# A change to a kernel

A Trainium2 kernel in raw Bass. Each change is traced through the code before it is run; then its result is given, and at the end why.

## The inputs

From the reference program:

~~~python
D_MODEL = 1024
BATCH = 1
SEQ = 512
DEPTH = 2
DEC_BATCH = 8
DEC_SEQ = 1
PAST_LEN = 256
PAGE_SIZE = 128
HEAD_DIM = 64
N_HEADS_A = D_MODEL // HEAD_DIM
N_HEADS_B = D_MODEL // HEAD_DIM
N_KV_B = N_HEADS_B // 4
DILATED = ((128, 1), (512, 4), (2048, 16))
N_DIL = len(DILATED)
BLOCK = 128
ROT_DIM = HEAD_DIM // 4
ROPE_THETA = 500000.0
N_GROUPS = 4
EXPERTS_PER_GROUP = 8
N_EXPERTS = N_GROUPS * EXPERTS_PER_GROUP
TOP_K = 2
D_EXPERT = D_MODEL // 4
N_A_LAYERS = DEPTH // 2
N_B_LAYERS = DEPTH - N_A_LAYERS
SB_BIAS_MIN = 2.0
SB_BIAS_MAX = 8.0
RMS_EPS = 1e-6
NEG_INF = -1e30
kernel_name = "yoco_stickbreak_dilated_hmoe_step"
~~~

The reference program's inputs, by name, type and shape:

~~~text
x_prompt: float32 [1, 512, 1024]
x_sample: float32 [8, 1, 1024]
cache_kv_a: float32 [1, 20, 128, 2, 16, 64]
cache_kv_b1: float32 [8, 128, 2, 4, 64]
cache_kv_b2: float32 [8, 256, 2, 4, 64]
cache_kv_b3: float32 [8, 256, 2, 4, 64]
page_table: int32 [8, 2]
g_attn: float32 [2, 1024]
g_ffn: float32 [2, 1024]
w_qkv_a: float32 [1, 1024, 3072]
w_o_a: float32 [1, 1024, 1024]
sb_bias: float32 [1, 16]
g_kv: float32 [1024]
w_kv_b: float32 [1024, 1536]
k_norm_b: float32 [3, 64]
w_q_b: float32 [1, 1024, 3072]
q_norm_b: float32 [1, 3, 64]
w_o_b: float32 [1, 1024, 1024]
w_router_group: float32 [2, 1024, 4]
b_router_group: float32 [2, 4]
w_router_expert: float32 [2, 1024, 32]
b_router_expert: float32 [2, 32]
w_gate: float32 [2, 32, 1024, 256]
w_up: float32 [2, 32, 1024, 256]
w_down: float32 [2, 32, 256, 1024]
~~~

## The kernel

This version passes the check below. Parts that the changes do not touch are left out, as marked.

~~~python
from contextlib import ExitStack, contextmanager
import numpy as np
import concourse.bass as bass
from concourse import mybir
F32 = mybir.dt.float32
I32 = mybir.dt.int32
ALU = mybir.AluOpType
ACT = mybir.ActivationFunctionType
AX_X = mybir.AxisListType.X
ds = bass.ds
D = 1024
SEQ, DEC = 512, 8
TOK = SEQ + DEC
HALF = TOK // 2
TILES = [(t, 128) for t in range(SEQ // 128)] + [(SEQ // 128, DEC)]
NT = len(TILES)
KT = D // 128
HD = 64
NH = D // HD
NPAIR = NH // 2
PAST, PAGE = 256, 128
NCH = PAST // PAGE
SCALE = HD ** -0.5
EPS = 1e-6
NEG = -1e30
NKV = NH // 4
NDIL = 3
KQ = 5 * HD
NG, NE, EPG = 4, 32, 8
# ... lines 30 to 33 left out
QSLOTS = 3
WSLOTS = 4
CONST = {}
# ... lines 37 to 43 left out
S1ROWS = PAST // 4 + 1 + PAST // 16 + 1 + 1
# ... lines 45 to 47 left out
        lo, hi = CONST[name]
# ... lines 49 to 57 left out
    half = HD // 8
# ... lines 59 to 90 left out
        self.sem, self.total, self.n, self.base = sem, 0, 0, 0
# ... lines 92 to 106 left out
def flat(ap):
    return ap.rearrange("p a b -> p (a b)")
def build(nc, a, outs):
    (y_prompt, y_sample, a_prompt, a_sample, b1p, b1s, b2p, b2s, b3p, b3s) = outs
    kv_out = ((b1p, b1s, 128), (b2p, b2s, SEQ), (b3p, b3s, SEQ))
# ... lines 112 to 116 left out
    q_rows = nc.dram_tensor("q_rows", [NDIL, DEC, NKV, 4 * HD], F32, kind="Internal").ap()
    with ExitStack() as ctx:
        def sb(name, shape, dt=F32, to=ctx):
            return to.enter_context(nc.sbuf_tensor(name, shape, dt))
        live, ended = [[]], []
        def sem(name):
            live[-1].append(nc.alloc_semaphore(name=name))
            return live[-1][-1]
# ... lines 125 to 133 left out
        ps = ctx.enter_context(nc.psum_tensor("ps", [128, 8 * 512], F32))
        def bank(b, n=1):
            return ps[:, 512 * b:512 * (b + n)]
# ... lines 137 to 141 left out
        ident, ones = C("ident"), C("ones")
        s_act, s_dve, s_pool = sem("act_steps"), sem("dve_steps"), sem("pool_steps")
        act_do, dve_do, pool_do = Steps(s_act), Steps(s_dve), Steps(s_pool)
# ... lines 145 to 150 left out
        class Norm:
            count = 0
            def __init__(self, gains):
# ... lines 154 to 156 left out
                self.s_g, self.s_ms, self.s_rstd = (nc.alloc_semaphore(name=f"{n}{self.k}") for n in
# ... lines 158 to 161 left out
            def square(self, act, t, junk):
                rows = TILES[t][1]
                if t:
                    act.wait_ge(self.s_ms, t)
                elif self.k:
                    act.wait_ge(last_norm[0].s_rstd, NT)
                nc.scalar.activation(junk[0:rows, :], x[0:rows, t, :], ACT.Square, scale=D ** -0.5,
                                     accum_out=ss[0:rows, t:t + 1]).then_inc(self.s_ms, 1)
# ... lines 170 to 180 left out
        def turn_normed(norm, outs_T, keep, prefetch):
            k, gains, s_g, s_rstd = norm.k, norm.gains, norm.s_g, norm.s_rstd
            s_xn, s_tp, s_ev = (sem(f"{n}{k}") for n in ("xn_ready", "xn_turned", "xnT_ready"))
            with ExitStack() as ph, nc.Block() as block:
# ... lines 185 to 193 left out
                def _(act):
                    for n, (t, rows, gi) in enumerate(units):
                        act.wait_ge(s_tp, n + 1)
                        src = bank(2 * (n % 2), 2).rearrange("p (k m) -> p k m", k=KT)
# ... lines 198 to 210 left out
                def _(pe):
                    for n, (t, rows, gi) in enumerate(units):
# ... lines 213 to 215 left out
                        dst = bank(2 * (n % 2), 2).rearrange("p (k m) -> p k m", k=KT)
# ... lines 217 to 221 left out
        with ExitStack() as ph, nc.Block() as block:
            junk = sb("junk0", [128, D], to=ph)
            @block.sync
            def _(sp):
                for t, rows in TILES:
                    src = a["x_prompt"][0, 128 * t:128 * t + 128, :] if t < 4 else a["x_sample"][:, 0, :]
# ... lines 228 to 244 left out
        class OutProjection:
# ... lines 246 to 253 left out
            def product(self, pe, turn, i, at=6):
                t, n = i // 2, i % 2
                k, pairs = 2 * (NT - 1) * turn + i, self.turns[turn]
                if i == 0:
                    pe.wait_ge(self.s_in[turn], 16 * len(pairs))
                if k >= 2:
                    pe.wait_ge(self.s_added, k - 1)
                for m in pairs:
                    last = nc.tensor.matmul(bank(at + n)[0:TILES[t][1], :], oT[:, m, 128 * t:128 * t + TILES[t][1]], self.w[m][:, 512 * n:512 * n + 512],
                                            start=(m == pairs[0]), stop=(m == pairs[-1]))
                last.then_inc(self.s_done, 1)
            def add(self, dve, turn, i, at=6):
                t, n = i // 2, i % 2
                dve.wait_ge(self.s_done, 2 * (NT - 1) * turn + i + 1)
                xh = x[0:TILES[t][1], t, 512 * n:512 * n + 512]
                nc.vector.tensor_tensor(xh, xh, bank(at + n)[0:TILES[t][1], :], ALU.add).then_inc(self.s_added, 1)
# ... lines 270 to 294 left out
        with ExitStack() as ph, nc.Block() as block:
            qkvT = sb("qkvT", [128, 3, TOK], to=ph)
            kv_tok = sb("kv_tok", [128, 2, NT, 128], to=ph)
            bias = sb("bias", [128, NH], to=ph)
# ... lines 299 to 308 left out
            kpast, qb = [vres[:, i, :] for i in range(3)], [vres[:, 3 + i, :] for i in range(QSLOTS)]
            qrow = vres[0:DEC, 5, :]
            prod = gain_row2
# ... lines 312 to 318 left out
            s_bias, s_pt, s_idx = sem("bias_in"), sem("pages_in"), sem("row_index_ready")
# ... lines 320 to 326 left out
            s_wq, s_qp, s_qc, s_qt, s_qr, s_qst = (sem(n) for n in ("wq_in", "sq_parts_done", "sq_parts_copied", "sq_summed",
                                                                    "sq_rows", "sq_stored"))
            s_qin = [sem(f"sq_in{i}") for i in range(QSLOTS)]
            s_z, s_e, s_zz, s_xp, s_lg, s_so, s_ct, s_lw, s_wt, s_pv, s_fin = (
                sem(n) for n in ("sz_done", "sprod_done", "sz_ready", "sexp_ready", "slog_ready", "ssoftplus", "stails", "slogw",
                                 "sweights", "spv_done", "so_ready"))
            s_ohd, s_oha, s_ot, s_op, s_od, s_oa, s_os = (
# ... lines 334 to 337 left out
            def units_in(n, part):
                lo, hi = (3 * n, 3 * n + 1) if part == 0 else (3 * n + 1, 3 * n + 3)
                return [u for u in range(lo, hi) if u < len(units)]
            @block.sync
            def _(sp):
# ... lines 343 to 351 left out
                queries = {0: (0, 1, 2), 1: (3,), 2: (4,), 3: (5, 6), 4: (7,)}
# ... lines 353 to 381 left out
            def _(pe):
                def project(m, n):
# ... lines 384 to 388 left out
                    half = SEQ // 2 if m == 0 else HALF
# ... lines 390 to 426 left out
                for n in range(NPAIR):
# ... lines 428 to 446 left out
                    else:
# ... lines 448 to 462 left out
                        nc.tensor.matmul(tails[:, 128:256], C("tri"), sps[:, 128:256], start=True, stop=True,
                                         skip_group_check=True).then_inc(s_ct, 1)
                    pe.wait_ge(s_aev, 2 * n + 2)
                    for c in range(4):
                        for x2 in range(2):
                            lo, hi = max(128 * c, 256 * x2), 256 * x2 + 256
# ... lines 469 to 521 left out
            def _(act):
                act_do.on(act)
                def proj_copy(m, n, h):
                    act.wait_ge(s_proj, 6 * n + 2 * m + h + 1)
                    half = SEQ // 2 if m == 0 else HALF
# ... lines 527 to 560 left out
                def square(t):
                    act.wait_ge(out_a.s_added, out_a.added(t))
                    norm.square(act, t, junk)
# ... lines 564 to 674 left out
            def _(pool):
# ... lines 676 to 678 left out
                def past(u, kind):
                    dst, signal = (vres[:, u, :], s_vres) if kind else (kpast[u % 3], s_k[u % 3])
# ... lines 681 to 715 left out
        def moe(layer, norm):
# ... lines 717 to 732 left out
            with ExitStack() as ph, nc.Block() as block:
# ... lines 734 to 772 left out
                s_st = [lsem(f"xn_stored{t}") for t in range(NT)]
# ... lines 774 to 875 left out
                def _(pe):
                    def turn_xn(t, rows):
# ... lines 878 to 880 left out
                        dst = bank(2 * (t % 2), 2).rearrange("p (k m) -> p k m", k=KT)
# ... lines 882 to 899 left out
                    nc.tensor.matmul(ranks[:, 0:(NT - 1) * NE], C("strict"), flat(oh[:, 2, 0:NT - 1]), start=True, stop=False,
                                     skip_group_check=True)
                    nc.tensor.matmul(ranks[:, NE:(NT - 1) * NE], ones, flat(run[:, 0:NT - 2]), start=False, stop=True,
                                     skip_group_check=True)
                    late = ranks[:, (NT - 1) * NE:NT * NE]
# ... lines 905 to 962 left out
                def _(act):
                    for t, rows in TILES:
# ... lines 965 to 967 left out
                        src = bank(2 * (t % 2), 2).rearrange("p (k m) -> p k m", k=KT)
# ... lines 969 to 1002 left out
                def _(dve):
# ... lines 1004 to 1058 left out
                    for k in range(2):
                        c = slice(NT * k, NT * k + NT)
                        V.tensor_tensor(at[:, c, :], C("iota64").unsqueeze(1).to_broadcast([128, NT, CAP]),
                                        place[:, c].unsqueeze(2).to_broadcast([128, NT, CAP]), ALU.is_equal).then_inc(s_at, 1)
# ... lines 1063 to 1091 left out
                    def over_places():
# ... lines 1093 to 1112 left out
                        V.tensor_tensor(at[:, :, :], C("iota64").unsqueeze(1).to_broadcast([128, 2 * NT, CAP]),
                                        place[:, :].unsqueeze(2).to_broadcast([128, 2 * NT, CAP]), ALU.is_equal).then_inc(o_at, 1)
# ... lines 1115 to 1131 left out
                    with further_blocks(dve, over_places) as (m, _):
                        dve.wait_ge(o_free, m + 1)
                        V.tensor_copy(oidx[:, :].unsqueeze(2), otab[:, :, ds(m, 1)]).then_inc(o_row, 1)
# ... lines 1135 to 1141 left out
                def _(pool):
                    PAIRS = NE // 2
                    def rows_of(table, n, i):
                        return bass.IndirectOffsetOnAxis(ap=table[:, n, i:i + 1], axis=0)
                    def gather(v):
                        if v >= 2:
                            pool.wait_ge(s_xt, 2 * (v - 1))
                        pool.indirect_dma_start(out=xs[v % 2][:, :], out_offset=None, in_=xn_rows, in_offset=rows_of(idx, 0, v),
                                                bounds_check=TOK - 1, oob_is_err=False).then_inc(s_xs[v % 2], 16)
                    def scatter(v):
                        for q in range(2):
                            pool.wait_ge(s_ye[q], 2 * v + 3)
                        pool.indirect_dma_start(out=y_rows, out_offset=rows_of(idx, 1, v), in_=ysb[v % 2][:, :], in_offset=None,
                                                bounds_check=2 * TOK - 1, oob_is_err=False).then_inc(s_yo[v % 2], 16)
# ... lines 1156 to 1161 left out
                    pool.wait_ge(s_cleared, 16 * (-(-2 * TOK // 128)))
                    pool.wait_ge(s_xz, 2)
                    for t in range(NT):
                        pool.wait_ge(s_st[t], 16)
# ... lines 1166 to 1174 left out
                    with further_blocks(pool, lambda: all_stored(pool), count) as (m, _):
# ... lines 1176 to 1179 left out
                        pool.indirect_dma_start(out=xs[0][0:CAP, :], out_offset=None, in_=xn_rows,
                                                in_offset=bass.IndirectOffsetOnAxis(ap=oidx[:, 0:1], axis=0),
                                                bounds_check=TOK - 1, oob_is_err=False).then_inc(o_xs, 16)
# ... lines 1183 to 1185 left out
                        pool.indirect_dma_start(out=y_rows, out_offset=bass.IndirectOffsetOnAxis(ap=oidx[:, 1:2], axis=0),
                                                in_=ysb[0][0:CAP, :], in_offset=None,
                                                bounds_check=2 * TOK - 1, oob_is_err=False).then_inc(o_yo, 16)
# ... lines 1189 to 1194 left out
            with ExitStack() as ph, nc.Block() as block:
# ... lines 1196 to 1202 left out
                def _(sp):
                    rows_back(sp, 0)
                    for t, rows in TILES:
                        sp.wait_ge(s_cb, 2 * t + 2)
                        dst = y_prompt[0, 128 * t:128 * t + 128, :] if t < 4 else y_sample[:, 0, :]
                        sp.dma_start(dst, x[0:rows, t, :]).then_inc(s_out, 16)
# ... lines 1209 to 1224 left out
        def layer_b(norm, next_norm):
            UW = HD + KQ
            STEPS, STEP0 = (4, 2, 2), (0, 4, 6)
            NSTEP, NPART, NCHUNK = sum(STEPS), 8, NT + 1
            wB = sb("wB", [128, NDIL, KT, UW], to=phB)
            w_kv = a["w_kv_b"].rearrange("(p t) n -> p t n", t=KT)
            w_q = a["w_q_b"][0].rearrange("(p t) n -> p t n", t=KT)
# ... lines 1232 to 1240 stand in the diff
                      arena[:, 4096:6144].rearrange("p (h b k) -> p h b k", h=4, b=4),
                      arena[:, 6144:8192].rearrange("p (h b k) -> p h b k", h=4, b=4)]
                pT = arena[:, 8192:10240].rearrange("p (i n) -> p i n", i=2)
                tok = sb("tok", [128, NDIL, NT, UW], to=ph)
                vo = sb("vo", [128, 2, NDIL, 4, HD], to=ph)
                qT = sb("qT", [128, 2, SEQ], to=ph)
                kT = sb("kT", [128, SEQ], to=ph)
                part = sb("part", [128, UW], to=ph)
                mx = sb("mx", [128, NDIL, 4, 4], to=ph)
                mo = sb("mo", [128, 2, 4, 4], to=ph)
                mres = sb("mres", [128, 4, 4], to=ph)
# ... lines 1252 to 1261 stand in the diff
                s_w, s_kvo = ([sem(f"b_{n}{g}") for g in range(NDIL)] for n in ("w_in", "kv_stored"))
                s_cb, s_xt, s_xc, s_gc, s_gn, s_gain, s_rso, s_rsi, s_ws, s_proj, s_ev, s_rope, s_kk = (
                    sem("b_" + n) for n in ("y_added", "x_turned", "xT_ready", "weight_gains_in", "head_gains_in", "gain_ready",
                                            "rstd_out", "rstd_by_residue", "weights_scaled", "proj_done", "proj_copied", "rope_done",
                                            "k_doubled"))
                s_tb, s_tbc, s_qk, s_sev, s_m0, s_mr, s_mo, s_mi, s_nr, s_nn, s_ex, s_tp, s_pta, s_ptd, s_pv, s_oc = (
                    sem("b_" + n) for n in ("qk_turned", "qk_copied", "scores_done", "scores_read", "near_max", "far_max", "max_out",
                                            "max_in", "far_max_ready", "near_max_ready", "exp_ready", "p_turned", "p_copied_act",
                                            "p_copied_dve", "pv_done", "o_read"))
                def kv_cols(j, g, which):
                    return ds(g * 512 + which * 256 + j * HD, HD)
                def rows_back(eng, k, some=TILES):
                    for t, rows in some:
                        r0 = TOK * k + 128 * t
# ... lines 1276 to 1281 left out
                def _(sp):
# ... lines 1283 to 1290 left out
                    def store_kv(j, g):
                        sp.wait_ge(s_rope, 3 * j + g + 1)
                        out_p, out_s, rows = kv_out[g]
                        for which, src in ((1, vo[:, j % 2, g]), (0, tok[:, g, 0:4, HD:2 * HD])):
                            dst = out_p[0, :, which, j, :]
                            if g:
                                sp.dma_start(dst.rearrange("(i r) e -> i r e", r=4), src).then_inc(s_kvo[g], 16)
                            else:
                                sp.dma_start(dst, src[:, 3, :]).then_inc(s_kvo[g], 16)
                        for which, c in ((1, 0), (0, HD)):
                            sp.dma_start(out_s[:, 0, which, j, :], tok[0:DEC, g, 4, c:c + HD]).then_inc(s_kvo[g], 16)
                        sp.dma_start(q_rows[g, :, j, :], tok[0:DEC, g, 4, 2 * HD:]).then_inc(s_kvo[g], 16)
                    def near_max(j):
                        sp.wait_ge(s_m0, j + 1)
                        sp.dma_start(m_rows[0].rearrange("(t p) h -> p t h", p=128), mx[:, 0]).then_inc(s_mo, 16)
                        sp.wait_ge(s_mo, 32 * j + 16)
                        sp.dma_start(mo[:, 0], m_rows[0].rearrange("(i r) h -> i r h", r=4)).then_inc(s_mi, 16)
                    def far_max(j):
                        sp.wait_ge(s_mr, j + 1)
# ... lines 1310 to 1315 stand in the diff
                    rows_back(sp, 0, TILES[1:])
                    sp.dma_start(gn[:, 0], a["k_norm_b"].partition_broadcast(128)).then_inc(s_gn, 16)
                    sp.dma_start(gn[:, 1], a["q_norm_b"][0].partition_broadcast(128)).then_inc(s_gn, 16)
                    load_unit(0, 1)
                    load_unit(0, 2)
                    sp.wait_ge(norm.s_rstd, NT)
# ... lines 1322 to 1326 left out
                    for j in range(NKV):
                        store_kv(j, 0)
                        store_kv(j, 1)
                        near_max(j)
                        if j < NKV - 1:
                            next_weights(j + 1, 2)
# ... lines 1333 to 1339 stand in the diff
                            next_weights(j + 2, 1)
                        elif j == NKV - 2:
                            for g in range(2):
                                sp.wait_ge(s_proj, NCHUNK * (3 * (NKV - 1) + g) + NT)
                                out_b.load(sp, 0, range(3 * g, 3 * g + 3))
                    for g in range(NDIL):
                        sp.wait_ge(s_kvo[g], 80 * NKV)
                @block.tensor
                def _(pe):
                    def turn_x(t, rows):
# ... lines 1350 to 1352 left out
                        dst = bank(2 + 2 * (t % 3), 2).rearrange("p (k m) -> p k m", k=KT)
                        for kt in range(KT):
                            last = nc.tensor.transpose(dst[:, kt, 0:rows], x[0:rows, t, kt:D:KT], ident[0:rows, 0:rows])
# ... lines 1356 to 1393 left out
                    def scores(j, g, s):
                        step = NSTEP * j + STEP0[g] + s
                        if s == 0:
                            pe.wait_ge(s_tbc, 3 * (3 * j + g) + 3)
                        if step:
                            pe.wait_ge(s_sev, step)
# ... lines 1400 to 1402 left out
                        pair, half = (s // 2, s % 2) if g == 0 else (s, 0)
                        def product(h, b, kb, o, width):
                            r = slice(64 * h, 64 * h + 64)
                            return nc.tensor.matmul(bank(4 + h)[:, o:o + width], qT[r, pair, 128 * b:128 * b + 128],
                                                    kT[r, 128 * kb:128 * kb + width], start=True, stop=True)
# ... lines 1408 to 1435 left out
                    def weigh(j, i):
# ... lines 1437 to 1442 left out
                        for n, (g, b, lo, o) in enumerate(blocks):
                            cols = slice(b, SEQ, 4) if g else slice(128 * b, 128 * b + 128)
                            v = vo[:, j % 2, g, b if g or lo else b - 1, :]
                            for out, held in ((bank(2), v), (bank(3), ones[:, 0:HD])):
                                for h in range(2):
                                    last = nc.tensor.matmul(out[64 * h:64 * h + 64, cols], held, pT[:, q % 2, 512 * h + 128 * o:512 * h + 128 * o + 128],
                                                            start=(s == 0 and n == 0), stop=(s == 3 and n == len(blocks) - 1),
                                                            skip_group_check=True)
                        last.then_inc(s_pv, 1)
# ... lines 1452 to 1462 left out
                    for j in range(NKV):
                        def ahead(u, c):
# ... lines 1465 to 1468 left out
                            elif (u, c) in GIVEN:
                                i = GIVEN[u, c]
                                if i == 0:
                                    pe.wait_ge(s_ev, NCHUNK * NDIL * NKV)
# ... lines 1473 to 1529 left out
                def _(act):
                    rows_back(act, 1)
                    for t, rows in TILES:
                        act.wait_ge(s_xt, t + 1)
                        src = bank(2 + 2 * (t % 3), 2).rearrange("p (k m) -> p k m", k=KT)
                        nc.scalar.activation(xT[:, :, 128 * t:128 * t + rows], src[:, :, 0:rows], ACT.Copy).then_inc(s_xc, 1)
                        norm.square(act, t, junk)
                    def turned(j, g):
# ... lines 1538 to 1554 left out
                    def p_copy(j, i):
# ... lines 1556 to 1559 left out
                        lo = 128 if i % 4 == 2 else 0
# ... lines 1561 to 1570 left out
                def _(dve):
# ... lines 1572 to 1581 left out
                    def scale(j, g):
# ... lines 1583 to 1586 left out
                    def evict(j, g, c):
# ... lines 1588 to 1591 left out
                        if c == 0:
                            if n == 1:
                                dve.wait_ge(s_rsi, 16)
                            if j:
                                dve.wait_ge(s_kvo[g], 80 * j)
                                dve.wait_ge(s_tb, 3 * (n - NDIL) + 3)
                            if j >= 2:
                                dve.wait_ge(s_pv, NPART * (j - 1))
# ... lines 1600 to 1607 left out
                    def soft(j, g, s, done=None):
                        step = NSTEP * j + STEP0[g] + s
                        dve.wait_ge(s_qk, step + 1)
                        if step == NSTEP * j and j:
                            dve.wait_ge(s_tp, 2 * NPART * j)
                        pair, half = (s // 2, s % 2) if g == 0 else (s, 0)
                        if g:
                            dst = sc[g][:, 2 * pair:2 * pair + 2]
# ... lines 1616 to 1619 left out
                        else:
                            dst = sc[0][:, 2 * pair:2 * pair + 2, 2 * half:2 * half + 2, :]
# ... lines 1622 to 1625 left out
                        dve.wait_ge(s_sev, step + 1)
# ... lines 1627 to 1641 left out
                    def p_copy(j, i):
                        q = NPART * j + i
                        dve.wait_ge(s_tp, 2 * q + 2)
                        if q >= 2:
                            dve.wait_ge(s_pv, q - 1)
                        lo = 128 if i % 4 == 2 else 0
                        V.tensor_copy(pT[:, q % 2, 512 + lo:1024], bank(7 - 2 * (i % 2))[:, lo:512]).then_inc(s_ptd, 1)
                    def finish_pair(j, pair):
                        dve.wait_ge(s_pv, NPART * j + 4 * pair + 4)
# ... lines 1651 to 1659 left out
                    V.tensor_scalar(gain[:, :, HD:].rearrange("p g (h e) -> p g h e", h=4),
                                    gn[:, 1].unsqueeze(2).to_broadcast([128, NDIL, 4, HD]), HD ** 0.5, None, ALU.mult).then_inc(s_gain, 1)
# ... lines 1662 to 1724 left out
                def _(pool):
# ... lines 1726 to 1731 left out
                    def front(j, g):
# ... lines 1733 to 1742 left out
                        shape = [128, NT, 5]
# ... lines 1744 to 1746 left out
                        pool_do(P.tensor_tensor(k4, k4, s4[:, :, :, 0:1].to_broadcast([128, NT, 5, HD]), ALU.mult))
                        pool_do(P.tensor_tensor(kq, kq, gain[:, g, :].unsqueeze(1).to_broadcast([128, NT, KQ]), ALU.mult))
                        x1, x2 = k4[:, :, :, 0:8], k4[:, :, :, 8:16]
                        cos, sin = (C(m).rearrange("p (t e) -> p t e", e=8).unsqueeze(2).to_broadcast([128, NT, 5, 8])
                                    for m in (("cosr", "sinr") if g else ("cos", "sin")))
                        pool_do(P.tensor_tensor(rp[:, 0], x1, cos, ALU.mult))
                        pool_do(P.tensor_tensor(rp[:, 1], x2, sin, ALU.mult))
                        pool_do(P.tensor_tensor(rp[:, 2], x2, cos, ALU.mult))
                        pool_do(P.tensor_tensor(rp[:, 3], x1, sin, ALU.mult))
                        pool_do(P.tensor_tensor(x1, rp[:, 0], rp[:, 1], ALU.subtract))
                        P.tensor_tensor(x2, rp[:, 2], rp[:, 3], ALU.add).then_inc(s_rope, 1)
                    for j in range(NKV):
                        for g in range(NDIL):
                            front(j, g)
# ... lines 1761 to 1824 stand in the diff
                                last = nc.tensor.matmul(bank(4)[64 * i:64 * i + 64, o:o + 8], oh_b[:, q, HD * j:HD * j + HD],
                                                        own[:, :, 4 * j + i:4 * j + i + 3:2], start=True, stop=True)
                    last.then_inc(s_ot, 1)
                    pe.wait_ge(s_fin, 2)
                    for n in range(2):
                        for half in range(2):
                            for q in range(4):
                                m = 2 * q + half
                                last = nc.tensor.matmul(bank(2 + n)[32 * q:32 * q + 32, :], oT[:, m, TOK - 32:TOK],
                                                        out_b.w[m][:, 512 * n:512 * n + 512], start=(half == 0), stop=(half == 1))
                    last.then_inc(s_op, 1)
                    pe.wait_ge(s_od, 1)
                    pe.wait_ge(s_oa, 1)
                    pe.wait_ge(out_b.s_added, out_b.total)
                    for n in range(2):
                        last = nc.tensor.matmul(bank(6 + n)[0:DEC, :], C("sel8"), prod[:, 512 * n:512 * n + 512], start=True, stop=True)
                    last.then_inc(s_os, 1)
                @block.vector
# ... lines 1843 to 1882 stand in the diff
                                      bank(4)[:, 32 * q:32 * q + 32].rearrange("p (j i m) -> p j m i", j=NKV, i=4)).then_inc(s_fin, 1)
                    dve.wait_ge(s_op, 1)
                    V.tensor_copy(prod[:, 0:512], bank(2)).then_inc(s_od, 1)
                    dve.wait_ge(s_os, 1)
                    for n in range(2):
                        xh = x[0:DEC, NT - 1, 512 * n:512 * n + 512]
                        V.tensor_tensor(xh, xh, bank(6 + n)[0:DEC, :], ALU.add).then_inc(out_b.s_added, 1)
# ... lines 1890 to 1911 stand in the diff
        s_out = sem("y_stored")
        norm_b, norm_ffn1 = Norm([]), Norm([a["g_ffn"][1]])
        with ExitStack() as phM:
            moe(0, norm)
        with ExitStack() as phB:
            layer_b(norm_b, norm_ffn1)
        with ExitStack() as phM:
            moe(1, norm_ffn1)
_INS = ["x_prompt", "x_sample", "cache_kv_a", "cache_kv_b1", "cache_kv_b2", "cache_kv_b3", "page_table", "g_attn", "g_ffn",
        "w_qkv_a", "w_o_a", "sb_bias", "g_kv", "w_kv_b", "k_norm_b", "w_q_b", "q_norm_b", "w_o_b", "w_router_group",
        "b_router_group", "w_router_expert", "b_router_expert", "w_gate", "w_up", "w_down"]
_OUTS = [(1, SEQ, D), (DEC, 1, D), (1, 1, SEQ, 2, NH, HD), (1, DEC, 1, 2, NH, HD),
         (1, 128, 2, NKV, HD), (DEC, 1, 2, NKV, HD), (1, SEQ, 2, NKV, HD), (DEC, 1, 2, NKV, HD),
         (1, SEQ, 2, NKV, HD), (DEC, 1, 2, NKV, HD)]
# ... lines 1926 to 1941 left out
~~~

## The check

Each version is built for the chip and then run in the instruction-level simulator with its race detector on. The run must end, and the outputs must be finite and agree with the reference within bounds. A version can fail by a data race, a semaphore race, a deadlock, NaN or inf, wrong values, a read of memory that it has not written, or a refusal by the build. The simulator fills memory that was never written with NaN and refuses most reads of bytes that still belong to an earlier tile. The race detector takes semaphore waits and drains, with what follows from them, as order. Queue order serves between TensorE's matmuls and transposes, except in the row-tile case below; on another engine it does not order a compute instruction's write after an earlier compute instruction's read, whatever the distance. It also counts as data races, when nothing orders them, two engines on one PSUM bank and 32-partition quadrant, reads included; two matmuls from different row tiles of one tiling mode into one bank and quadrant; and two Pool instructions in which different Q7 cores both read or both write the same 16 partitions, the cores being counted from each operand's start partition. A wait on an engine's compute instruction covers its earlier compute instructions. Most reads of SBUF or PSUM bytes last written under another tensor's name are refused, padding included.

## Change 1, to the kernel above

~~~diff
--- before.py
+++ after.py
@@ -1232,9 +1232,14 @@
             w_flat = wB[:, :, :, :].rearrange("p g k n -> p (g k n)")
             out_b = OutProjection("b", a["w_o_b"][0], [w_flat[:, D * m:D * m + D] for m in range(NPAIR)], (tuple(range(6)), (6, 7)))
             GIVEN = {(1, c): c for c in range(6)} | {(2, 0): 6, (2, 1): 7}
+            xT = sb("xT_b", [128, KT, TOK], to=phB)
+            late = sb("late_b", [128, DEC * 2 * NKV * HD], to=phB)
+            past_k, past_v = (buf[:, 0:DEC * 2 * NKV * HD].rearrange("p (b i n) -> p b i n", b=DEC, i=2) for buf in (flat(xT), late))
+            n1, n2 = PAST // 4 + 1, PAST // 16 + 1
+            ranges = ((1, 0, n1), (2, n1, n1 + n2), (0, n1 + n2, S1ROWS))
+            s_past = [sem(f"bs_past_{n}_in") for n in "kv"]
             live.append([])
             with ExitStack() as ph, nc.Block() as block:
-                xT = sb("xT_b", [128, KT, TOK], to=ph)
                 arena = sb("arena_b", [128, 2 * NT * D], to=ph)
                 yr = arena[:, :].rearrange("p (k n) -> p k n", n=D)
                 sc = [arena[:, 0:4096].rearrange("p (h b k) -> p h b k", h=4, b=4),
@@ -1252,10 +1257,13 @@
                 neg = sb("neg", [128, 2, 4, 4], to=ph)
                 rsr = sb("rsr", [128, 4], to=ph)
                 gcol = sb("gcol", [128, 2, KT], to=ph)
-                sq = sb("sq", [128, NT, KQ], to=ph)
-                rp = sb("rp", [128, 4, NT, 5, 8], to=ph)
-                gn = sb("gn", [128, 2, NDIL, HD], to=ph)
-                gain = sb("gain", [128, NDIL, KQ], to=ph)
+                ends = [0]
+                for width in (NT * KQ, 4 * NT * 5 * 8, 2 * NDIL * HD, NDIL * KQ):
+                    ends.append(ends[-1] + width)
+                sq = late[:, ends[0]:ends[1]].rearrange("p (t n) -> p t n", t=NT)
+                rp = late[:, ends[1]:ends[2]].rearrange("p (i t h e) -> p i t h e", i=4, t=NT, h=5)
+                gn = late[:, ends[2]:ends[3]].rearrange("p (i g e) -> p i g e", i=2, g=NDIL)
+                gain = late[:, ends[3]:ends[4]].rearrange("p (g n) -> p g n", g=NDIL)
                 orec = gain_row[:, 0:SEQ]
                 junk = flat(sq)[:, 0:D]
                 s_gt = [sem(f"b_y_back{k}") for k in range(2 * NT)]
@@ -1310,6 +1318,13 @@
                         sp.dma_start(m_rows[1].rearrange("(i r) h -> i r h", r=4), mres[:, :, :]).then_inc(s_mo, 16)
                         sp.wait_ge(s_mo, 32 * j + 32)
                         sp.dma_start(mo[:, 1], m_rows[1].rearrange("(t p) h -> p t h", p=128)).then_inc(s_mi, 16)
+                    def load_past(c, dst):
+                        def rows(cache, step):
+                            src = a[cache] if step == 1 else a[cache][:, 0:PAST:step]
+                            return src.rearrange("b s c h e -> s b c (h e)")[:, :, c, :]
+                        sp.dma_start(dst[:, :, 0, :], rows("cache_kv_b1", 1)).then_inc(s_past[c], 16)
+                        sp.dma_start(dst[0:n1 - 1, :, 1, :], rows("cache_kv_b2", 4)).then_inc(s_past[c], 16)
+                        sp.dma_start(dst[n1:n1 + n2 - 1, :, 1, :], rows("cache_kv_b3", 16)).then_inc(s_past[c], 16)
                     sp.dma_start(gcol[:, 0], a["g_kv"].rearrange("(p t) -> p t", t=KT)).then_inc(s_gc, 16)
                     sp.dma_start(gcol[:, 1], a["g_attn"][1].rearrange("(p t) -> p t", t=KT)).then_inc(s_gc, 16)
                     load_unit(0, 0)
@@ -1333,7 +1348,10 @@
                         else:
                             sp.wait_ge(s_proj, NCHUNK * NDIL * NKV)
                             out_b.load(sp, 1, (6, 7))
+                            load_past(0, past_k)
                         store_kv(j, 2)
+                        if j == NKV - 1:
+                            load_past(1, past_v)
                         far_max(j)
                         if j < NKV - 2:
                             next_weights(j + 2, 0)
@@ -1761,64 +1779,98 @@
                     pool_do.done()
             last_norm[0] = norm
             ended.append(live.pop())
-            n1, n2 = PAST // 4 + 1, PAST // 16 + 1
+            SLOTS, QROWS = 128 + S1ROWS, NDIL * DEC
             with ExitStack() as ph, nc.Block() as block:
-                kb = sb("kb", [128, DEC, 2, 512], to=ph)
-                qb = sb("qb", [128, 2, DEC, D], to=ph)
+                q_tok = sb("q_tok", [QROWS, D], to=ph)
+                qm = sb("q_masked", [128, 2, QROWS, 32], to=ph)
+                keysT = sb("past_kT", [128, DEC, 2, SLOTS], to=ph)
+                pr = sb("pr", [128, 2, SLOTS], to=ph)
+                pt = sb("ptb", [128, 2, 2, 128], to=ph)
                 oh_b = sb("oh_b", [128, 2, NKV * HD], to=ph)
-                s_oh0, s_ohc, s_ot = (sem("bs_" + n) for n in ("heads_zeroed", "heads_copied", "heads_turned"))
-                s_op, s_od, s_oa, s_os = (sem("bs_" + n) for n in ("parts_done", "parts_copied_dve", "parts_copied_act", "parts_summed"))
                 prod = sb("prodb", [128, D], to=ph)
                 junk = sb("junk_s", [128, D], to=ph)
-                SS = sb("SS", [128, 2, DEC, NH], to=ph)
-                pr = sb("pr", [128, 256], to=ph)
-                pt = sb("ptb", [128, 2, 128], to=ph)
-                sml = sb("sml", [128, 4], to=ph)
-                s_kb = [[sem(f"bs_keys_in{b}_{tile}") for tile in range(2)] for b in range(DEC)]
-                s_own = sem("bs_own_in")
-                s_e, s_z, s_st, s_mm, s_xx, s_pn, s_pt, s_pc, s_pv, s_fin = (
-                    sem("bs_" + n) for n in ("prod_done", "scores", "turned", "max", "exp", "normed",
-                                             "p_turned", "p_copied", "pv_done", "o_ready"))
-                ranges = ((1, 0, n1), (2, n1, n1 + n2), (0, n1 + n2, S1ROWS))
+                sml = sb("sml", [128, 4, 2], to=ph)
+                s_op, s_od, s_oa, s_os = (sem("bs_" + n) for n in ("parts_done", "parts_copied_dve", "parts_copied_act", "parts_summed"))
+                s_own = [sem(f"bs_own_{n}_in") for n in "kv"]
+                s_qin, s_qz, s_qt, s_qm, s_kt, s_kd, s_ka, s_sc, s_mm, s_xx, s_rc = (
+                    sem("bs_" + n) for n in ("queries_in", "queries_zeroed", "queries_turned", "queries_ready", "keys_turned",
+                                             "keys_copied_dve", "keys_copied_act", "scores_done", "max_ready", "exp_ready", "sums_inverted"))
+                s_pt, s_pd, s_pa, s_pv, s_ohc, s_ot, s_fin = (
+                    sem("bs_" + n) for n in ("p_turned", "p_copied_dve", "p_copied_act", "pv_done", "heads_copied", "heads_turned", "o_ready"))
+                def scores_of(q):
+                    return bank(5)[:, SLOTS * q:SLOTS * q + SLOTS]
+                def keys_bank(b):
+                    return bank(b % 4)[:, 0:2 * SLOTS].rearrange("p (m s) -> p m s", m=2)
                 @block.sync
                 def _(sp):
+                    for c, dst in ((0, past_k), (1, past_v)):
+                        for g, lo, hi in ranges:
+                            sp.dma_start(dst[hi - 1:hi, :, 1, :], kv_out[g][1][:, :, c].rearrange("b a h e -> a b (h e)")).then_inc(s_own[c], 16)
+                        if c == 0:
+                            sp.dma_start(q_tok[:, :], q_rows.rearrange("g b j n -> (g b) (j n)")).then_inc(s_qin, 16)
                     next_norm.load(sp)
-                    def queries(g, b, rows, tile, lo):
-                        q = q_rows[g, b].partition_broadcast(rows)
-                        sp.dma_start(qb[lo:lo + rows, tile, b, :].rearrange("p (j e) -> p j e", j=NKV), q).then_inc(s_kb[b][tile], 16)
-                    for b in range(DEC):
-                        queries(0, b, 128, 0, 0)
-                        sp.dma_start(kb[:, b, 0, :], a["cache_kv_b1"][b].rearrange("s c h e -> s (c h e)")).then_inc(s_kb[b][0], 16)
-                        if b == 0:
-                            for g, lo, hi in ranges:
-                                sp.dma_start(kb[hi - 1:hi, :, 1, :], kv_out[g][1].rearrange("b a c h e -> a b (c h e)")).then_inc(s_own, 16)
-                        for g, lo, hi in ranges:
-                            queries(g, b, hi - lo, 1, lo)
-                        sp.dma_start(kb[0:n1 - 1, b, 1, :], a["cache_kv_b2"][b, 0:PAST:4].rearrange("s c h e -> s (c h e)")).then_inc(s_kb[b][1], 16)
-                        sp.dma_start(kb[n1:n1 + n2 - 1, b, 1, :], a["cache_kv_b3"][b, 0:PAST:16].rearrange("s c h e -> s (c h e)")).then_inc(s_kb[b][1], 16)
                 @block.tensor
                 def _(pe):
-                    for i in range(8):
-                        out_b.product(pe, 1, i)
-                    pe.wait_ge(s_z, 2 * DEC + 1)
-                    for tile in range(2):
-                        last = nc.tensor.transpose(bank(4)[:, 128 * tile:128 * tile + 128], SS[:, tile].rearrange("p b h -> p (b h)"), ident)
-                    last.then_inc(s_st, 1)
-                    pe.wait_ge(s_pn, 1)
-                    for tile in range(2):
-                        last = nc.tensor.transpose(bank(5)[:, 128 * tile:128 * tile + 128], pr[:, 128 * tile:128 * tile + 128], ident)
+                    def turn_keys(b):
+                        if b >= 4:
+                            pe.wait_ge(s_ka if b % 2 else s_kd, (b - 4) // 2 + 1)
+                        for m in range(2):
+                            for tile, rows in ((0, 128), (1, S1ROWS)):
+                                last = nc.tensor.transpose(keys_bank(b)[:, m, 128 * tile:128 * tile + rows],
+                                                           past_k[0:rows, b, tile, 128 * m:128 * m + 128], ident[0:rows, 0:rows])
+                        last.then_inc(s_kt, 1)
+                    out_b.product(pe, 1, 0)
+                    out_b.product(pe, 1, 1)
+                    pe.wait_ge(s_past[0], 48)
+                    pe.wait_ge(s_own[0], 48)
+                    for b in range(4):
+                        turn_keys(b)
+                    pe.wait_ge(s_qin, 16)
+                    for j in range(NKV):
+                        for i in range(4):
+                            o = QROWS * (4 * (j // 2) + i)
+                            last = nc.tensor.matmul(bank(4)[64 * (j % 2):64 * (j % 2) + 64, o:o + QROWS],
+                                                    q_tok[:, 4 * HD * j + HD * i:4 * HD * j + HD * i + HD], ident[0:QROWS, 0:QROWS],
+                                                    start=True, stop=True)
+                    last.then_inc(s_qt, 1)
+                    out_b.product(pe, 1, 2)
+                    for b in range(4, DEC):
+                        turn_keys(b)
+                    out_b.product(pe, 1, 3)
+                    pe.wait_ge(s_qm, 4)
+                    pe.wait_ge(s_kd, 4)
+                    pe.wait_ge(s_ka, 4)
+                    for q in range(2):
+                        for g, lo, hi in ((0, 0, 128),) + tuple((g, 128 + lo, 128 + hi) for g, lo, hi in ranges):
+                            for m in range(2):
+                                for i in range(4):
+                                    last = nc.tensor.matmul(scores_of(q)[32 * i:32 * i + 32, lo:hi], qm[:, m, DEC * g + 4 * q + i, :],
+                                                            keysT[:, 4 * q + i, m, lo:hi], start=(m == 0), stop=(m == 1),
+                                                            skip_group_check=True)
+                    last.then_inc(s_sc, 1)
+                    out_b.product(pe, 1, 4)
+                    out_b.product(pe, 1, 5)
+                    pe.wait_ge(s_xx, 2)
+                    for tile, rows in ((0, 128), (1, S1ROWS)):
+                        for q in range(2):
+                            o = 256 * tile + 128 * q
+                            last = nc.tensor.transpose(bank(4)[0:rows, o:o + 128], pr[:, q, 128 * tile:128 * tile + rows], ident)
                     last.then_inc(s_pt, 1)
-                    pe.wait_ge(s_pc, 1)
-                    for b in range(DEC):
+                    out_b.product(pe, 1, 6)
+                    pe.wait_ge(s_pd, 1)
+                    pe.wait_ge(s_pa, 1)
+                    pe.wait_ge(s_past[1], 48)
+                    pe.wait_ge(s_own[1], 48)
+                    for q in range(2):
                         for tile, rows in ((0, 128), (1, S1ROWS)):
-                            last = nc.tensor.matmul(bank(b // 4)[32 * (b % 4):32 * (b % 4) + NH, 0:NKV * HD],
-                                                    pt[0:rows, tile, NH * b:NH * b + NH], kb[0:rows, b, tile, 256:512],
-                                                    start=(tile == 0), stop=(tile == 1))
-                        if b % 4 == 3:
-                            last.then_inc(s_pv, 1)
+                            for i in range(4):
+                                last = nc.tensor.matmul(bank(q)[32 * i:32 * i + 32, 0:NKV * HD], pt[0:rows, tile, q, 32 * i:32 * i + 32],
+                                                        past_v[0:rows, 4 * q + i, tile, :], start=(tile == 0), stop=(tile == 1))
+                        last.then_inc(s_pv, 1)
+                    out_b.product(pe, 1, 7)
                     own = ident.rearrange("p (i h) -> p i h", i=4)
                     for q in range(2):
-                        pe.wait_ge(s_ohc, 4 * q + 4)
+                        pe.wait_ge(s_ohc, q + 1)
                         for j in range(NKV):
                             for i in range(2):
                                 o = 32 * q + 8 * j
@@ -1843,40 +1895,41 @@
                 def _(dve):
                     dve_do.on(dve)
                     V = nc.vector
-                    V.memset(flat(oh_b), 0.0).then_inc(s_oh0, 1)
-                    V.memset(SS[:, 1, :, :], NEG).then_inc(s_z, 1)
-                    dve.wait_ge(s_z, 1)
-                    for u in range(2 * DEC):
-                        b, tile = u // 2, u % 2
-                        rows = 128 if tile == 0 else S1ROWS
-                        dve.wait_ge(s_kb[b][tile], 16 * (5 if tile else 2))
-                        if u == 1:
-                            dve.wait_ge(s_own, 16 * NDIL)
-                        shape = [rows, NKV, 4, HD]
-                        V.tensor_tensor(prod[0:rows, :].rearrange("p (j i e) -> p j i e", j=NKV, i=4),
-                                        kb[0:rows, b, tile, 0:256].rearrange("p (j e) -> p j e", j=NKV).unsqueeze(2).to_broadcast(shape),
-                                        qb[0:rows, tile, b, :].rearrange("p (j i e) -> p j i e", j=NKV, i=4), ALU.mult).then_inc(s_e, 1)
-                        dve.wait_ge(s_e, u + 1)
-                        V.reduce_sum(SS[0:rows, tile, b, :], prod[0:rows, :].rearrange("p (h e) -> p h e", e=HD), AX_X).then_inc(s_z, 1)
-                        dve.wait_ge(s_z, u + 2)
-                        if tile and b:
-                            out_b.add(dve, 1, b - 1)
-                    out_b.add(dve, 1, DEC - 1)
-                    dve.wait_ge(s_st, 1)
-                    dve_do(V.tensor_scalar(pr[:, :], bank(4)[:, 0:256], SCALE, None, ALU.mult))
-                    dve_do(V.tensor_reduce(sml[:, 0:1], pr[:, :], AX_X, ALU.max))
-                    V.tensor_scalar(sml[:, 1:2], sml[:, 0:1], -1.0, None, ALU.mult).then_inc(s_mm, 1)
-                    dve.wait_ge(s_xx, 1)
-                    dve_do(V.reciprocal(sml[:, 3:4], sml[:, 2:3]))
-                    V.tensor_scalar(pr[:, :], pr[:, :], sml[:, 3:4], None, ALU.mult).then_inc(s_pn, 1)
+                    rows_of = [slice(64 * half, 64 * half + 64) for half in range(2)]
+                    def copy_keys(b):
+                        dve.wait_ge(s_kt, b + 1)
+                        V.tensor_copy(keysT[:, b], keys_bank(b)).then_inc(s_kd, 1)
+                    out_b.add(dve, 1, 0)
+                    out_b.add(dve, 1, 1)
+                    copy_keys(0)
+                    copy_keys(2)
+                    dve.wait_ge(s_qt, 1)
+                    dve.wait_ge(s_qz, 1)
+                    turned = bank(4)[:, 0:8 * QROWS].rearrange("p (m i r) -> p m r i", m=2, i=4)
+                    for m in range(2):
+                        for half, r in enumerate(rows_of):
+                            h = 8 * m + 4 * half
+                            V.tensor_copy(qm[r, m, :, h:h + 4], turned[r, m]).then_inc(s_qm, 1)
+                    out_b.add(dve, 1, 2)
+                    copy_keys(4)
+                    copy_keys(6)
+                    out_b.add(dve, 1, 3)
+                    dve.wait_ge(s_sc, 1)
+                    both = bank(5)[:, 0:2 * SLOTS].rearrange("p (q s) -> p q s", q=2)
+                    dve_do(V.tensor_reduce(sml[:, 0, :], both, AX_X, ALU.max))
+                    V.tensor_scalar(sml[:, 1, :], sml[:, 0, :], -SCALE, None, ALU.mult).then_inc(s_mm, 1)
+                    out_b.add(dve, 1, 4)
+                    out_b.add(dve, 1, 5)
+                    dve.wait_ge(s_xx, 2)
+                    V.reciprocal(sml[:, 3, :], sml[:, 2, :]).then_inc(s_rc, 1)
                     dve.wait_ge(s_pt, 1)
-                    V.tensor_copy(pt[:, :, :].rearrange("p a b -> p (a b)"), bank(5)[:, 0:256]).then_inc(s_pc, 1)
-                    dve.wait_ge(s_oh0, 1)
+                    V.tensor_copy(flat(pt[:, 0]), bank(4)[:, 0:256]).then_inc(s_pd, 1)
+                    out_b.add(dve, 1, 6)
+                    dve.wait_ge(s_rc, 1)
                     for q in range(2):
                         dve.wait_ge(s_pv, q + 1)
-                        for i in range(4):
-                            rows = slice(32 * i, 32 * i + NH)
-                            V.tensor_copy(oh_b[rows, q, :], bank(q)[rows, 0:NKV * HD]).then_inc(s_ohc, 1)
+                        V.tensor_scalar(oh_b[:, q, :], bank(q)[:, 0:NKV * HD], sml[:, 3, q:q + 1], None, ALU.mult).then_inc(s_ohc, 1)
+                    out_b.add(dve, 1, 7)
                     dve.wait_ge(s_ot, 1)
                     for q in range(2):
                         V.tensor_copy(oT[:, :, SEQ + 4 * q:SEQ + 4 * q + 4].rearrange("p (j m) i -> p j m i", m=2),
@@ -1890,22 +1943,32 @@
                     dve_do.done()
                 @block.scalar
                 def _(act):
+                    def copy_keys(b):
+                        act.wait_ge(s_kt, b + 1)
+                        nc.scalar.activation(keysT[:, b], keys_bank(b), ACT.Copy).then_inc(s_ka, 1)
                     def square(t):
                         act.wait_ge(out_b.s_added, out_b.added(t))
                         next_norm.square(act, t, junk)
-                    for t in range(3):
-                        square(t)
+                    for b in (1, 3, 5, 7):
+                        copy_keys(b)
+                    square(0)
                     act.wait_ge(s_mm, 1)
-                    nc.scalar.activation(pr[:, :], pr[:, :], ACT.Exp, bias=sml[:, 1:2], accum_out=sml[:, 2:3]).then_inc(s_xx, 1)
+                    for q in range(2):
+                        nc.scalar.activation(pr[:, q, :], scores_of(q), ACT.Exp, bias=sml[:, 1, q:q + 1], scale=SCALE,
+                                             accum_out=sml[:, 2, q:q + 1]).then_inc(s_xx, 1)
+                    square(1)
+                    act.wait_ge(s_pt, 1)
+                    nc.scalar.activation(flat(pt[0:S1ROWS, 1]), bank(4)[0:S1ROWS, 256:512], ACT.Copy).then_inc(s_pa, 1)
+                    square(2)
+                    act.wait_ge(s_op, 1)
+                    nc.scalar.activation(prod[:, 512:D], bank(3), ACT.Copy).then_inc(s_oa, 1)
                     square(3)
-                    act.wait_ge(s_op, 1)
-                    act.wait_ge(s_z, 2 * DEC + 1)
-                    nc.scalar.activation(prod[:, 512:D], bank(3), ACT.Copy).then_inc(s_oa, 1)
                     square(4)
                 @block.gpsimd
                 def _(pool):
                     pool_do.on(pool)
                     clear_ended()
+                    nc.gpsimd.memset(qm[:, :, :, :], 0.0).then_inc(s_qz, 1)
                     for t in range(NT - 1):
                         next_norm.power(pool, t)
                     pool_do.done()
~~~

### Trace

1. Hunks.
- H1: `xT` moves to `phB`. New: `late` [128, 4096], views `past_k` (over `xT`) and `past_v` (over `late`), `s_past`.
- H2: `sq`, `rp`, `gn`, `gain` become views of `late`.
- H3: `load_past`, three DMAs per call on `s_past[c]`.
- H4: at j=3, `load_past(0)` after the `s_proj` wait and `load_past(1)` after `store_kv(3,2)`.
- H5: the sample block gets new tiles and semaphores. TensorE writes banks 0-3 (keys), 4 (queries, p), 5 (scores), 0-1 (pv).
- H6: the VectorE body is rewritten, without the NEG memset or the `oh_b` memset.
- H7: ScalarE copies odd keys, does two Exps and copies `pt[:,1]`. Pool zeroes `qm`.

2. Numbers. n1=65, n2=17, S1ROWS=65+17+1=83, SLOTS=211, QROWS=24.
- `ranges` = (1,0,65), (2,65,82), (0,82,83).
- `ends` = 0, 1600, 2400, 2784, 3744, within 4096. `flat(xT)` has 4160 columns, enough for 4096.
- `keys_bank` and both scores need 422 ≤ 512 columns. The queries need 8·24=192.
- `late` replaces 3744 words with 4096, and the second block loses `kb` and `qb`, so space is not pressed.

3. Does `load_past(0)` overwrite `xT` too early? It follows `sp.wait_ge(s_proj, NCHUNK * NDIL * NKV)` = 72, all projection chunks, 6·3·4. That wait covers earlier TensorE instructions, and with them ScalarE's writes of `xT`. The projection body is left out. The bytes stay under the name `xT_b`.

4. Does `load_past(1)` overwrite `late` too early?
- `store_kv(3,2)` waits `s_rope ≥ 12`, the last Pool `front`. Its `pool_do` steps read `gain` and `rp`.
- `junk` is written by the squares, all behind `sp.wait_ge(norm.s_rstd, NT)`.
- `gn` is read in the `s_gain` instructions, which precede Pool's use of `gain`.
- The uses of `sq` (lines 1733 to 1746) are left out.
- The printed users of `late` are all ordered before the DMA.

5. Written rows. Tile 0 gets rows 0-127. Tile 1 gets rows 0-63 from b2 (256/4=64) and rows 65-80 from b3 (16). The own DMAs fill rows 64, 81 and 82. Reads use `0:83`, so all are written. TensorE waits 48 on `s_past[c]` and on `s_own[c]`, the full three DMAs each. The `kv_out` and `q_rows` stores end under `s_kvo[g] ≥ 320` in the first block. The own rows are disjoint from the rows `load_past` writes.

6. Key banks.
- `turn_keys(4)` waits `s_kd ≥ 1`, the copy of b=0 out of bank 0. b=5 waits `s_ka ≥ 1`, b=6 `s_kd ≥ 2`, b=7 `s_ka ≥ 2`.
- Even b goes to VectorE (banks 0, 2) and odd b to ScalarE (banks 1, 3), so no two readers share a key bank.
- Contraction rows 128 and 83 both start at partition 0.

7. Queries. The bank 4 matmuls have K=24 and M=64, at partitions 0 or 64. All 128×192 elements are written before `s_qt`. The four copies into `qm` wait `s_qt` and `s_qz`. Head h = 8m+4·half+i = 4j+i with j = 2m+half, matching `keysT`, whose partitions hold kv heads 2m and 2m+1. Columns 16-31 of `qm` stay zero.

8. Score accumulation in bank 5. For each range, m=0 starts four groups in four quadrants, and m=1 adds to them before the next start. The Trainium skill, "PSUM — Partial Sum Buffer", states that a start clears bits, not data, over the bank and the written quadrants only. Finished ranges therefore keep their values. Columns 0-127, 128-192, 193-209 and 210 cover all 211. The query row `DEC*g + 4q + i` matches `(g b)`. Zero rows give score 0, max 0 and sum 211, all finite.

9. Bank 5 readers. VectorE's reduce runs after `s_sc`. ScalarE's Exp waits `s_mm`, raised by a later VectorE instruction, which covers the reduce. The two readers are ordered.

10. Bank 4, p transposes. They wait `s_xx ≥ 2`, which follows `s_mm` and so the `qm` copies out of bank 4; the overwrite is ordered. They write [0:128, 0:256] and [0:83, 256:512], and the last raises `s_pt`.

11. Who reads bank 4 after `s_pt`?
- VectorE: `dve.wait_ge(s_pt, 1)`, then `V.tensor_copy(flat(pt[:, 0]), bank(4)[:, 0:256])`, quadrants 0-3.
- ScalarE: `act.wait_ge(s_pt, 1)`, then the Copy from `bank(4)[0:S1ROWS, 256:512]`, quadrants 0-2.

12. Does anything order those two reads?
- ScalarE's earlier waits are `s_kt`, `s_mm`, `s_pt`, and those of `square(0)` and `square(1)`.
- The VectorE copy sits between `add(5)` and `add(6)`. `added(1)` orders ScalarE after it only if it needs add 6 or later.
- `added` is left out. The printed `add` has `t = i // 2`, so tile 1 is complete with add 3. The passing code calls `square(3)` after adds ending at i=7, which is consistent with that.
- There is no wait on `s_pd` on ScalarE.
- VectorE's latest waits before its copy are `s_xx ≥ 2` (the Exps, before ScalarE's copy), `s_pt`, and `s_done` for products 4 and 5, issued before `pe.wait_ge(s_pa, 1)`. There is no wait on `s_pa` on VectorE.
- The skill's PSUM page states that a ScalarE read and a VectorE read on one bank and quadrant collide, even on disjoint columns. The check counts this case as a data race.
- Both engines are released by the same increment onto bank 4, quadrants 0-2, unordered: a data race.

13. Deadlock before that point?
- Product i waits for add i-2, and add i waits for product i.
- TensorE order: products 0 and 1, keys 0-3, queries, product 2, keys 4-7, product 3, then `s_qm ≥ 4`, `s_kd ≥ 4`, `s_ka ≥ 4`.
- VectorE reaches `copy_keys(6)` after add 2, with `s_kt ≥ 7` available.
- `square(0)` needs add 1 and `square(1)` needs add 3.
- Products 4 and 5 precede the `s_xx` wait, and `s_mm` precedes add 4.
- Every wait can be met, so both engines reach the bank 4 reads.

14. The rest.
- The pv matmuls into banks 0-1 follow `s_kd ≥ 4` and `s_ka ≥ 4`, and wait `s_pd` and `s_pa`. Their groups are per quadrant, with the start at tile 0.
- The reciprocal is guarded by `s_xx ≥ 2` before and `s_rc` after.
- `oh_b` is written on all 128 partitions, so the removed memset leaves no hole. `s_ohc ≥ q+1` matches two increments.
- The `s_ot` matmuls into bank 4 follow both copies through `s_pd` and `s_pa`.
- The removed `s_z` wait guarded `prod`, which VectorE no longer uses as scratch.
- Product 7 waits add 5. Add 7 precedes `s_ot` on VectorE, and product 7 precedes it on TensorE.

15. Weighing. Shapes, banks and start partitions show no ground for refusal, no unwritten read appears, and the arithmetic matches. The unordered ScalarE and VectorE reads of bank 4 in step 12 hold on every schedule and are reached. The `late` reuse in step 4 rests partly on unprinted lines, but a fault there would be a data race too. The version is expected to fail with a data race.

Verdict before the run: it fails with a data race (chance of passing: 5 in 100).

### Result

The version failed with a data race.

~~~text
PsumBankConflict: PSUM bank conflict (core 0): Activation READ(ps) and the earlier DVE READ(ps) both use PSUM bank 4, partitions 0-31, and nothing orders them: the earlier instruction is DVE instruction #656 and engine Activation is only synchronized with DVE instructions through #652.
Prior Instruction I-7464 : DVE TensorCopy wait:S[bs_p_turned]>=1 out=[dt.float32@ptb_set:[[512, 128], [1, 256]]] in=[dt.float32@ps_set+2048:[[4096, 128], [1, 256]]]  update:S[bs_p_copied_dve]++1
Current Instruction I-7502 : ACT Activation wait:S[bs_p_turned]>=1 out=[dt.float32@ptb_set+256:[[512, 83], [1, 256]]] in=[dt.float32@ps_set+2304:[[4096, 83], [1, 256]], 0, 1, 0] func=ActivationFunctionType.Copy  update:S[bs_p_copied_act]++1
~~~

## Trying a fix

Step 12 found this fault. DVE instruction I-7464 copies `bank(4)[:, 0:256]`, ACT instruction I-7502 reads columns 256 to 511 of bank 4; both wait only `bs_p_turned`. DVE #656 lies beyond #652, the last that ACT is synchronized with. ScalarE needs a wait on `s_pd`.

~~~diff
--- before.py
+++ after.py
@@ -1959,4 +1959,5 @@
                     square(1)
                     act.wait_ge(s_pt, 1)
+                    act.wait_ge(s_pd, 1)
                     nc.scalar.activation(flat(pt[0:S1ROWS, 1]), bank(4)[0:S1ROWS, 256:512], ACT.Copy).then_inc(s_pa, 1)
                     square(2)
~~~

The new wait puts ScalarE's read of bank 4 after VectorE's copy. That copy needs only `s_xx`, `s_pt` and adds 4 and 5, none of which waits for `s_pa`, so no cycle arises. TensorE still waits for both copies before it reuses bank 4. Other printed VectorE and ScalarE reads use different banks or are ordered. The main risk is a second fault in the reuse of `late`, which rests partly on left-out lines. Chance of passing: 87 in 100.

The patched version passed the check.

The pass confirms that `act.wait_ge(s_pd, 1)` cures the race and adds no deadlock; it shows nothing for the chip, where the patched version was not run. The patch keeps the split between the engines but gives up the overlap of the two copies out of `ps`. Another place to mend is where TensorE puts the tile 1 transposes: in a bank free by then, such as bank 3, both copies could overlap.

## Why change 1 failed

The rule that decides the case is the check's: two engines may not use one PSUM bank and 32-partition quadrant unordered, reads included. In the kernel before the change, VectorE alone copied both halves of the transposed weights, so no second reader existed.

A chip would be harmed too where the two reads overlap in time (not run): the Trainium skill, "PSUM — Partial Sum Buffer", states that such reads raise a collision error and mostly return wrong data.

The trace in hindsight. Steps 11 and 12 decided it, and they hold.

Step 12 inferred the left-out `added` from `t = i // 2`; the message shows that `square(1)` does not order ScalarE after the copy. Steps 3 and 4 rested partly on left-out lines: the projection body and the uses of `sq`. The patched version keeps the reuse of `xT` and `late` and passes, so the check finds no race there. That pass also settles the space question that step 2 left unsummed. The trace named no second fault, and the run showed none.

To carry over. When a PSUM evacuation is split between ScalarE and VectorE behind one semaphore, work out the bank and quadrants of each read. Disjoint columns of one bank do not separate them; they need different banks, different quadrants, or a wait between them.
